# A change to a kernel

A Trainium2 kernel in Tile. Each change is traced through the code before it is run; then its result is given, and at the end why.

## The inputs

From the reference program:

~~~python
D_MODEL = 1024
BATCH = 1
SEQ = 512
DEPTH = 2
GRID_W = 64
CTX_LEN = 256
N_EVEN = (DEPTH + 1) // 2
N_ODD = DEPTH // 2
N_HEADS = 8
Q_LORA = 384
KV_LORA = 256
NOPE_DIM = 64
ROPE_DIM = 32
QK_DIM = NOPE_DIM + ROPE_DIM
V_DIM = 64
ROPE_THETA = 10000.0
Q_BLOCK = 128
CONV_CH = 512
CONV_W = 31
A_IN = Q_LORA + KV_LORA + ROPE_DIM + 2 * CONV_CH
MIX_WIDTH = N_HEADS * V_DIM + CONV_CH
SG_DIM = 2 * D_MODEL
CHUNK = 128
SG_GROUPS = 8
SG_CH = SG_DIM // SG_GROUPS
N_GROUPS = 4
EXPERTS_PER_GROUP = 8
N_EXPERTS = N_GROUPS * EXPERTS_PER_GROUP
TOP_K = 2
D_EXPERT = 256
kernel_name = "hybrid_mla_conformer_gmlp_hmoe_dit"
~~~

The reference program's inputs, by name, type and shape:

~~~text
x: float32 [1, 512, 1024]
c: float32 [1, 1024]
ctx: float32 [1, 256, 1024]
c_ctx: float32 [1024]
w_ada: float32 [2, 1024, 6144]
b_ada: float32 [2, 6144]
norm1_g: float32 [2, 1024]
norm2_g: float32 [2, 1024]
a_w_in: float32 [1, 1024, 1696]
a_q_norm_g: float32 [1, 384]
a_w_uq: float32 [1, 384, 768]
a_kv_norm_g: float32 [1, 256]
a_w_ukv: float32 [1, 256, 1024]
a_q_g: float32 [1, 96]
a_k_g: float32 [1, 96]
b_w_dw: float32 [1, 31, 512]
b_b_dw: float32 [1, 512]
b_ln_g: float32 [1, 512]
b_ln_b: float32 [1, 512]
ab_w_out: float32 [1, 1024, 1024]
c_w_in: float32 [1, 1024, 4096]
c_b_in: float32 [1, 4096]
c_ln_g: float32 [1, 2048]
c_ln_b: float32 [1, 2048]
c_w_s: float32 [1, 8, 128, 128]
c_b_s: float32 [1, 8, 128]
c_w_out: float32 [1, 2048, 1024]
moe_w_group: float32 [2, 1024, 4]
moe_b_group: float32 [2, 4]
moe_w_router: float32 [2, 4, 1024, 8]
moe_b_router: float32 [2, 4, 8]
moe_w_gate: float32 [2, 32, 1024, 256]
moe_w_up: float32 [2, 32, 1024, 256]
moe_w_down: float32 [2, 32, 256, 1024]
~~~

## The kernel

This version passes the check below. Parts that the changes do not touch are left out, as marked.

~~~python
import math
import numpy as np
from contextlib import ExitStack, contextmanager
import concourse.bass as bass
import concourse.tile as tile
from concourse import mybir
F32 = mybir.dt.float32
F32R = mybir.dt.float32r
BF16 = mybir.dt.bfloat16
I32 = mybir.dt.int32
AF = mybir.ActivationFunctionType
OP = mybir.AluOpType
AX = mybir.AxisListType
PSUM = bass.MemoryType.PSUM
DRAM = bass.MemoryType.DRAM
P = 128
D = 1024
NT = 4
BIG = 3.0e38
SLOT = 64
# ... lines 21 to 24 left out
def row_bc(ap, n):
    return bass.AP(tensor=ap.tensor, offset=ap.offset, ap=[[0, P], [1, n]])
class K:
    pass
class Later:
    def __init__(self):
        self.q, self.bg, self.rate, self.credit = [], [], 1.0, 0.0
# ... lines 32 to 35 left out
    def tick(self):
        for e in self.q:
            e[0] -= 1
        due = [e for e in self.q if e[0] <= 0]
        self.q = [e for e in self.q if e[0] > 0]
        for e in due:
# ... lines 42 to 56 left out
def rsqrt(k, dst, src, shape, tag):
    nc = k.nc
    y = k.small.tile(shape, F32, name="rs_y", tag="rsy" + tag)
    a = k.small.tile(shape, F32, name="rs_a", tag="rsa" + tag)
    yi = y.bitcast(I32)
    nc.vector.tensor_scalar(yi, src.bitcast(I32), 1, None, op0=OP.arith_shift_right)
    nc.vector.tensor_scalar(yi, yi, -1.0, float(0x5F3759DF), op0=OP.mult, op1=OP.add)
    for it in range(3):
        nc.vector.tensor_tensor(a, y, y, op=OP.mult)
        nc.vector.scalar_tensor_tensor(a, a, -0.5, src, op0=OP.mult, op1=OP.mult)
        nc.vector.scalar_tensor_tensor(dst if it == 2 else y, a, 1.5, y, op0=OP.add, op1=OP.mult)
def rms(k, dst, ss, width, shape, tag):
    nc = k.nc
    m = k.small.tile(shape, F32, name="rm_m", tag="rmm" + tag, bufs=2)
    y = k.small.tile(shape, F32, name="rm_y", tag="rmy" + tag, bufs=2)
    a = k.small.tile(shape, F32, name="rm_a", tag="rma" + tag, bufs=2)
    nc.scalar.activation(y, ss, AF.Sqrt, bias=k.eps6, scale=1.0 / width)
    nc.vector.tensor_scalar(m, ss, 1.0 / width, EPS, op0=OP.mult, op1=OP.add)
    nc.vector.reciprocal(y, y)
    nc.vector.tensor_tensor(a, y, y, op=OP.mult)
    nc.vector.scalar_tensor_tensor(a, a, -0.5, m, op0=OP.mult, op1=OP.mult)
    nc.vector.scalar_tensor_tensor(dst, a, 1.5, y, op0=OP.add, op1=OP.mult)
def logits_of(k, rows, wr, pl, c0):
    nc = k.nc
    t = k.work.tile([P, 4, P], F32, name="h2T", tag="w2", bufs=NW2)
    ps = bank(k, "ps_t")
    for c in range(4):
        nc.tensor.transpose(ps[:, c * P:(c + 1) * P], rows[:, c * P:(c + 1) * P], k.ident)
    nc.scalar.copy(t.rearrange("p a b -> p (a b)"), ps)
# ... lines 86 to 93 stand in the diff
        self.er = k.small.tile([P, 2, NT], F32, name="er", tag="er")
    def tile(self, i):
        k, v, sm = self.k, self.k.nc.vector, self.k.small
        g, e = self.lg[:, i, 0:4], self.lg[:, i, 4:36]
        mx, er = self.mx, self.er
        r4 = k.rio[:, 28:32]
        t4 = sm.tile([P, 4], F32, name="t4", tag="rt4", bufs=2)
        gr = sm.tile([P, 1], F32, name="gr", tag="rgr", bufs=2)
        t = sm.tile([P, 32], F32, name="t32", tag="rt32", bufs=2)
        em = sm.tile([P, 32], F32, name="em", tag="rem", bufs=2)
        v.tensor_reduce(mx[:, 0, i:i + 1], g, axis=AX.X, op=OP.max)
        v.scalar_tensor_tensor(t4, g, mx[:, 0, i:i + 1], r4, op0=OP.is_ge, op1=OP.mult)
        v.tensor_reduce(gr, t4, axis=AX.X, op=OP.max)
        v.tensor_scalar(t4, r4, gr, -BIG, op0=OP.not_equal, op1=OP.mult)
        v.tensor_tensor(em.rearrange("p (g x) -> p g x", g=4), e.rearrange("p (g x) -> p g x", g=4),
                        t4[:, :, None].to_broadcast([P, 4, 8]), op=OP.add)
        for c in range(2):
            m, r = mx[:, 1 + c, i:i + 1], er[:, c, i:i + 1]
            v.tensor_reduce(m, em, axis=AX.X, op=OP.max)
            v.scalar_tensor_tensor(t, em, m, k.rio, op0=OP.is_ge, op1=OP.mult)
            v.tensor_reduce(r, t, axis=AX.X, op=OP.max)
            v.tensor_scalar(self.EL[:, c, i], k.rio, r, None, op0=OP.is_equal)
            if c == 0:
                v.scalar_tensor_tensor(em, self.EL[:, 0, i], -BIG, em, op0=OP.mult, op1=OP.add)
            v.tensor_scalar(self.EL[:, 2 + c, i], k.rio, r, None, op0=OP.is_lt)
        for q in range(2):
            v.tensor_tensor(self.Eb[:, i, 32 * q:32 * q + 32], self.EL[:, 2 * q, i], self.EL[:, 2 * q + 1, i], op=OP.add)
    def end(self, res):
        k = self.k
        nc, v, sm = k.nc, k.nc.vector, k.small
# ... lines 124 to 133 left out
        tmp = k.work.tile([P, 2, 8, 32], F32, name="tmp", tag="w2", bufs=NW2)
        v.tensor_tensor(tmp[:, 0].rearrange("p (c t) e -> p c t e", c=2), E,
                        rk[:, 0:128].rearrange("p (t e) -> p t e", e=32)[:, None].to_broadcast([P, 2, NT, 32]), op=OP.mult)
        v.tensor_reduce(ro[:, 0], tmp[:, 0], axis=AX.X, op=OP.add)
# ... lines 138 to 142 left out
        R = [k.work.tile([P, 4, P], BF16, name="R", tag="w2", bufs=NW2) for _ in range(2)]
        io = lambda n, w: k.iota_bf[:, None, 0:w].to_broadcast([P, n, w])
        for a in range(2):
            v.tensor_tensor(B0[:, :, :, a], E.rearrange("p c t (e x) -> p (c t) e x", e=2)[:, :, :, 0],
                            k.tok[:, a][:, :, None].to_broadcast([P, 8, 2]), op=OP.mult)
        v.tensor_copy(fb[:, 0], ro[:, 0])
        v.tensor_tensor(R0, io(8, 64), fb[:, 0][:, :, None].to_broadcast([P, 8, 64]), op=OP.is_equal)
# ... lines 150 to 153 left out
        pin(v.tensor_tensor(tmp[:, 1], E.rearrange("p c t e -> p (c t) e"), pc[:, 32:64][:, None, :].to_broadcast([P, 8, 32]), op=OP.mult))
        v.tensor_reduce(ro[:, 1], tmp[:, 1], axis=AX.X, op=OP.add)
        it = sm.tile([P, 6, 8], I32, name="it", tag="it")
# ... lines 157 to 159 left out
        v.tensor_scalar(it[:, 4], it[:, 3], 127, None, op0=OP.bitwise_and)
# ... lines 161 to 163 left out
        with nc.allow_low_precision(reason="whole numbers under 512"):
            v.tensor_reduce(res.g0, p0[:, 0:2], axis=AX.X, op=OP.add)
        v.tensor_tensor(B[:, 1], k.iota[:, 0:8][:, None, :].to_broadcast([P, 8, 8]), ft[:, 1][:, :, None].to_broadcast([P, 8, 8]), op=OP.is_equal)
        for a in range(2):
            v.tensor_tensor(B[:, a], B[:, 1], k.tok[:, a][:, :, None].to_broadcast([P, 8, 8]), op=OP.mult)
        for c in range(2):
            v.tensor_tensor(R[c], io(4, P), fb[:, 1, 4 * c:4 * c + 4][:, :, None].to_broadcast([P, 4, P]), op=OP.is_equal)
        for q in range(8):
            nc.tensor.matmul(pp[:, 0:16], R[q // 4][:, q % 4], B[:, :, q], start=(q == 0), stop=(q == 7))
        with nc.allow_low_precision(reason="whole numbers under 512"):
            v.tensor_reduce(res.gi, pp[:, 0:16].rearrange("p (a n) -> p n a", a=2), axis=AX.X, op=OP.add)
        pin(v.tensor_copy(it[:, 0], ro[:, 0]))
        v.tensor_scalar(it[:, 1], it[:, 0], 63, None, op0=OP.bitwise_and)
        v.tensor_scalar(it[:, 2], it[:, 0], 6, 5, op0=OP.arith_shift_right, op1=OP.logical_shift_left)
        v.scalar_tensor_tensor(ft[:, 2], ft[:, 4], SLOT - 1024.0, it[:, 1], op0=OP.add, op1=OP.max)
        v.scalar_tensor_tensor(ft[:, 3], it[:, 2], 32.0, self.er.rearrange("p c t -> p (c t)"), op0=OP.add, op1=OP.subtract)
        self.cc = sm.tile([P, 64], F32, name="cc", tag="cc")
        v.tensor_copy(self.cc, pc[:, 0:64])
        self.ft = ft
    def starts(self, res):
        k, cc = self.k, self.cc
        v = k.nc.vector
        cm = k.small.tile([P, 16], F32, name="cm", tag="cm")
        for r in range(8):
            v.tensor_scalar(res.start[:, r], cc[:, 32:64], float(SLOT * r), 1024.0 - SLOT, op0=OP.add, op1=OP.min)
        v.tensor_tensor(cm, cc[:, 0:16], cc[:, 16:32], op=OP.max)
        v.tensor_copy(res.cnt[:, 0, :], cm)
        res.most = k.work.tile([P, 1], I32, name="most", tag="most")
        v.tensor_reduce(res.most, cm, axis=AX.X, op=OP.max)
        v.tensor_scalar(cc[:, 0:32], cc[:, 0:32], float(SLOT), None, op0=OP.is_gt)
        v.scalar_tensor_tensor(res.cnt[:, 2, :], cc[:, 16:32], 2.0, cc[:, 0:16], op0=OP.mult, op1=OP.add)
        v.tensor_scalar(cc[:, 0:16], cm, 2.0 * SLOT, None, op0=OP.is_gt)
        v.scalar_tensor_tensor(res.cnt[:, 3, :], res.cnt[:, 2, :], 3.0, cc[:, 0:16], op0=OP.is_equal, op1=OP.max)
        v.tensor_scalar(cm, cm, float(SLOT - 1), None, op0=OP.add)
        v.tensor_copy(res.cnt[:, 1, :], cm)
        v.tensor_scalar(res.cnt[:, 1, :], res.cnt[:, 1, :], 6, None, op0=OP.arith_shift_right)
        d = k.small.tile([P, 2, 16], F32, name="d", tag="rd")
        v.tensor_scalar(d[:, 0], res.cnt[:, 2, :], 2.0, None, op0=OP.is_equal)
# ... lines 202 to 204 left out
    def weights(self, res):
        k, mx = self.k, self.mx
        nc, v, sm = k.nc, k.nc.vector, k.small
# ... lines 208 to 213 left out
        self.S = k.work.tile([P, 2, 4, P], F32, name="S", tag="S")
        self.C = [k.work.tile([P, 4, 2, 64], F32, name="C", tag=f"C{c}") for c in range(2)]
        v.tensor_tensor(ex, self.lg[:, :, 0:4], mx[:, 0][:, :, None].to_broadcast([P, NT, 4]), op=OP.subtract)
# ... lines 217 to 220 left out
        for c in range(2):
            v.tensor_tensor(self.S[:, c], i2, self.ft[:, 2, 4 * c:4 * c + 4][:, :, None].to_broadcast([P, 4, P]), op=OP.is_equal)
        v.tensor_reduce(den, ex, axis=AX.X, op=OP.add)
# ... lines 224 to 226 left out
        v.tensor_tensor(w[:, 1], w[:, 0], dl, op=OP.mult)
    def columns(self, r):
        k = self.k
        v = k.nc.vector
        b = lambda a: a[:, :, None].to_broadcast([P, 4, 64])
        f = self.ft[:, 3]
        if r:
            f = k.small.tile([P, 8], F32, name="fr", tag="fr")
            v.tensor_scalar(f, self.ft[:, 3], -32.0 * r, None, op0=OP.add)
        for c, C in enumerate(self.C):
# ... lines 237 to 243 stand in the diff
def pair(j):
    return 8 * (j % 2) + j // 2
class Stream:
    def __init__(self, k, l):
        self.k, self.l, self.n, self.t, self.more = k, l, 0, {}, -1
    def emit(self, n=1, done=None):
        k, l = self.k, self.l
        for _ in range(n):
            if self.n == 96:
                return
            p, j = divmod(self.n, 6)
            self.n += 1
            p = pair(p)
            e = p + 16 * (j % 2)
            shape = [P, 4, 512] if j < 4 else [P, 2, D]
            if self.more == done:
                self.more = (self.n - 1) // 6
                t = k.work.tile(shape, F32, name="w", tag="more")
            else:
                t = W(k, shape, "w")
            if j < 4:
                k.nc.sync.dma_start(t, k.w_gu[l, e, j // 2])
            else:
                k.nc.sync.dma_start(t, k.w_down[l, e])
            self.t[p, j] = t
# ... lines 269 to 272 left out
def moe_bufs(k):
    m = K()
    ps = [k.psum.tile([P, 512], F32, name=f"mps{i}", tag=f"mps{i}", bufs=1) for i in range(8)]
    m.pg, m.ph, m.py, m.po = ps[0], ps[1], ps[2:4], ps[4:8]
    m.xT = k.work.tile([P, 8, P], F32, name="xT", tag="xT")
    m.mix = k.work.tile([P, D], F32, name="mix", tag="mix")
    m.xr = m.mix[:, 0:512].rearrange("p (c s) -> p c s", c=8)
    m.sg, m.h = m.mix[:, 512:768], m.mix[:, 768:1024]
    m.row = [k.work.tile([P, D], F32, name=f"row{i}", tag=f"y{i}") for i in range(2)]
    m.g2 = k.work.tile([P, D], F32, name="g2", tag="g2")
    m.hT = m.sg.rearrange("p (f s) -> p f s", f=2)
    m.xs = [W(k, [P, 2, D], "xs") for _ in range(4)]
    m.ic = k.small.tile([P, 2], I32, name="ic", tag="ic")
    m.t4 = k.small.tile([P, NT], F32, name="t4", tag="t4")
    m.tw = k.small.tile([P, 2, 2], F32, name="tw", tag="tw")
# ... lines 288 to 302 left out
class Outs:
    def __init__(self, oh, y):
        self.oh, self.y = oh, y
        self.left = ()
    def where(self, k, m, tok):
        eng = k.nc.vector
        eng.tensor_scalar(m.t4, k.noff, tok, None, op0=OP.add)
        eng.tensor_tensor(self.oh.rearrange("p (i t) -> p i t", i=NT), k.iota[:, None, :].to_broadcast([P, NT, P]),
                                m.t4[:, :, None].to_broadcast([P, NT, P]), op=OP.is_equal)
    def add(self, k, m, X, tiles):
        for i in tiles:
            for n in range(2):
                self.add_half(k, m, X, i, n)
    def sum_half(self, k, po, i, n, start=True, stop=True):
        for y in self.y:
            k.nc.tensor.matmul(po, self.oh[:, i * P:i * P + P], y[:, 512 * n:512 * n + 512],
                               start=start and y is self.y[0], stop=stop and y is self.y[-1])
    def add_half(self, k, m, X, i, n, side=SIDE):
        c = slice(512 * n, 512 * n + 512)
        po = m.po[(2 * i + n) % 4]
        if (i, n) in self.left:
            m.one.sum_half(k, po, i, n, stop=False)
        self.sum_half(k, po, i, n, (i, n) not in self.left)
        if (i, n) in side:
            k.nc.scalar.copy(m.tmp, po)
            k.nc.gpsimd.tensor_tensor(X[i][:, c], X[i][:, c], m.tmp, op=OP.add)
            return
        k.nc.vector.tensor_tensor(X[i][:, c], X[i][:, c], po, op=OP.add)
def weigh(k, m, py, w, s, c, hi, lo):
    nc = k.nc
    nc.vector.scalar_tensor_tensor(py[s], py[s], w[s], m.g2[s, c], op0=OP.mult, op1=OP.mult)
    nc.scalar.copy(hi, py[s])
    return lambda: nc.vector.tensor_tensor(lo, py[s], hi.bitcast(F32), op=OP.subtract)
def down(k, m, st, p):
    nc = k.nc
    for n in range(2):
        for f in range(2):
            for h in range(2):
                nc.tensor.matmul(m.py[n][64 * h:64 * h + 64, :], m.hT[:, f, 64 * h:64 * h + 64],
                                 st.dn(p, h, f)[:, 512 * n:512 * n + 512], start=(f == 0), stop=(f == 1))
def weighed(k, m, w, tok):
    m.one.where(k, m, tok)
    parts = []
    for n in range(2):
        c = slice(512 * n, 512 * n + 512)
# ... lines 348 to 354 stand in the diff
        for q, s in enumerate((a, b)):
            nc.tensor.matmul(m.ph[s, 256:512], m.xr[:, c], st.gu(p, h, c)[:, 256 * q:256 * q + 256], start=(c == 0), stop=(c == 7))
    nc.scalar.activation(m.sg[a], m.ph[a, 256:512], AF.Silu)
    nc.vector.tensor_tensor(m.h[a], m.sg[a], m.ph[b, 256:512], op=OP.mult)
    fill(0)
    turn(k, m, 64)
    fill(1)
# ... lines 362 to 367 stand in the diff
        c = slice(512 * q, 512 * q + 512)
        parts.append(weigh(k, m, m.py[1], w, s, c, m.two.y[0][s, c], m.two.y[0][o, c]))
    for low in parts:
        low()
def experts(k, l, m, st, res, rt, h2d, X, ahead, done):
    nc, tc = k.nc, k.tc
    def count(row, p, most):
        return nc.values_load(res.cnt[0:1, row, p:p + 1], min_val=0, max_val=most,
                              skip_runtime_bounds_check_because="counts of at most 512 tokens")
    PE = mybir.EngineType.PE
    def ahead_of(label, row, p, most, limit):
        c = nc.values_load(res.cnt[0:1, row, p:p + 1], engines=(PE,), min_val=0, max_val=most,
                           skip_runtime_bounds_check_because="counts of at most 512 tokens")
        tc.mark_branch_hint_location(label, hint=c > limit, engines=(PE,))
    def window(x, at, act=False):
        e = mybir.EngineType
        o = nc.values_load(at, engines=(e.Activation if act else e.DVE,), min_val=0, max_val=1024 - SLOT,
                           skip_runtime_bounds_check_because="starts of at most 960")
        for c in range(4):
            (nc.scalar.copy if act else nc.vector.tensor_copy)(x[:, 2 * c:2 * c + 2], m.xs[c][:, :, bass.ds(o, SLOT)])
    def windows(j):
        p = pair(j)
        for h in range(2):
            window(m.xT[:, :, 64 * h:64 * h + 64], res.start[0:1, 0, p + 16 * h:p + 16 * h + 1], True)
    w = k.work.tile([P, 2, D], F32, name="rows", tag="more")
    a, b = m.row[::-1]
    stage = [w[:, 0], w[:, 1], a, b, m.g2, a, b, m.g2, a]
    def gather(n):
        nc.gpsimd.indirect_dma_start(out=stage[n], out_offset=None, in_=h2d[:, :],
                                     in_offset=bass.IndirectOffsetOnAxis(ap=res.g0 if n == 0 else res.gi[:, n - 1:n], axis=0))
    def rows(n):
# ... lines 399 to 401 left out
            for c in range(4):
                nc.tensor.transpose(ps[:, c * P:c * P + P], g[:, (4 * b + c) * P:(4 * b + c + 1) * P], k.ident)
            for c in range(4):
                f = 4 * b + c
                d = m.xT[:, f] if n == 0 else m.xs[f // 2][:, f % 2, (n - 1) * P:n * P]
                ab = k.a2c[:, f:f + 1], k.shc[:, f:f + 1]
                if b:
                    nc.vector.tensor_scalar(d, ps[:, c * P:c * P + P], *ab, op0=OP.mult, op1=OP.add)
                else:
                    nc.scalar.activation(d, ps[:, c * P:c * P + P], AF.Identity, scale=ab[0], bias=ab[1])
# ... lines 412 to 425 stand in the diff
            if q == "w":
                rt.weights(res)
                nc.scalar.activation(m.t4[:, 0:1], k.eps6, AF.Silu)
            elif q == "c":
                rt.columns(0)
            elif q == "s":
                rt.starts(res)
            else:
                rounds()
        if n == 1:
            st.emit(1, -1)
        if 5 <= n + 3 < 9 and n + 3 >= NG:
            gather(n + 3)
        for q in FIRST.get(n, ""):
# ... lines 440 to 442 left out
                act(k, m)
            elif q == "t":
                turn(k, m)
            elif q == "d":
                ahead_of(f"few{l}_0", 0, pair(0), 512, SLOT)
                down(k, m, st, pair(0))
            else:
                windows(1)
    row_tile(k, l, 5, [m.g2])
    with tc.If(nc.values_load(res.most[0:1], min_val=0, max_val=512, skip_runtime_bounds_check_because="counts of at most 512 tokens") > 2 * SLOT):
# ... lines 453 to 474 stand in the diff
        window(m.xr, res.second[0:1, p:p + 1], True)
# ... lines 476 to 481 stand in the diff
            with tc.If(count(2, p, 3) == 2) as other:
                again(k, m, st, p, 1, *one(1, p + 16), fill)
            with other.Else():
                again(k, m, st, p, 0, *one(1, p), fill)
        def others(before, after):
            with tc.If(count(2, p, 3) == 3):
                window(m.xr, res.start[0:1, 1, p + 16:p + 17])
                again(k, m, st, p, 1, *one(1, p + 16), before)
                after()
            with tc.If(count(0, p, 512) > 2 * SLOT):
                nr = count(1, p, 8)
                with tc.For_i(2, nr, 1) as r:
                    for h in range(2):
                        at = bass.ds(r * 32 + p + 16 * h, 1)
                        nc.vector.tensor_copy(m.ic[:, h:h + 1], res.start.rearrange("p r e -> p (r e)")[:, at])
                        nc.vector.tensor_copy(m.tw[:, h, 0:1], res.w.rearrange("p r e -> p (r e)")[:, at])
                        nc.vector.tensor_copy(m.tw[:, h, 1:2], res.tok.rearrange("p r e -> p (r e)")[:, at])
                    for h in range(2):
                        window(m.xr, m.ic[0:1, h:h + 1])
                        again(k, m, st, p, h, m.tw[:, h, 0:1], m.tw[:, h, 1:2], before)
                        after()
        two = lambda: m.two.add(k, m, X, range(4))
        few = tc.If(count(0, p, 512) <= SLOT, preferred_fallthrough_block=False, label=f"few{l}_{j}")
        with few as more:
            if not last:
                first(j + 1, m.one)
            elif l == 1:
                for n, i in ends:
                    m.one.add_half(k, m, X, i, n, ())
                    done(i, n)
        with more.Else():
            if not last:
                def fill(q):
                    for i, n in FILL[q]:
                        m.one.add_half(k, m, X, i, n)
                ahead_of(f"both{l}_{j}", 3, p, 1, 0)
                second(fill)
                both = tc.If(count(3, p, 1) <= 0, preferred_fallthrough_block=False, label=f"both{l}_{j}")
                with both as rest:
                    pass
                with rest.Else():
                    for i, n in LEFT:
                        m.one.add_half(k, m, X, i, n)
                    nc.vector.tensor_scalar(m.one.oh, m.one.oh, 0.0, None, op0=OP.mult)
                    others(lambda q: m.two.add(k, m, X, (2 * q, 2 * q + 1)), lambda: None)
                m.two.left = LEFT
                first(j + 1, m.two)
                m.two.left = ()
            elif l == 0:
                second(lambda q: None)
                two()
                with tc.If(count(3, p, 1) > 0):
                    others(lambda q: None, two)
            else:
                with tc.If(count(3, p, 1) > 0) as rare:
                    second(lambda q: None)
                    two()
                    others(lambda q: None, two)
                    for n, i in ends:
                        m.one.add_half(k, m, X, i, n, ())
                        done(i, n)
                with rare.Else():
                    ps = m.po + [m.pg, m.py[0], m.ph]
                    def sums(q):
                        for e in range(4 * q, min(7, 4 * q + 4)):
                            m.one.sum_half(k, ps[e], ends[e][1], ends[e][0], stop=False)
                    second(sums)
                    for e, (n, i) in enumerate(ends):
                        c = slice(512 * n, 512 * n + 512)
                        if e == 7:
                            m.one.sum_half(k, ps[0], i, n, stop=False)
                        m.two.sum_half(k, ps[e % 7], i, n, start=False)
                        nc.vector.tensor_tensor(X[i][:, c], X[i][:, c], ps[e % 7], op=OP.add)
                        done(i, n)
        st.emit(6, j)
        if j == 14:
            ahead()
    if l == 0:
        nc.scalar.activation(m.t4[:, 0:1], k.eps6, AF.Sqrt)
        done(lambda i, n: m.one.add_half(k, m, X, i, n, SIDE0))
def W(k, shape, name, dt=F32):
    return k.big.tile(shape, dt, name=name, tag="W")
# ... lines 564 to 571 left out
def split(k, hi, lo, src, eng=None, pin=None):
    for i in (k.nc.scalar.copy(hi, src), (eng or k.nc.vector).tensor_tensor(lo, src, hi.bitcast(F32), op=OP.subtract)):
        if pin:
            pin(i)
def ada(k, l, g):
    nc = k.nc
    ps = bank(k, "ps_ada")
    for c in range(8):
        w = W(k, [P, 2048], "wada")
# ... lines 581 to 583 left out
        if c == 7 - ROWAHEAD:
            br = k.work.tile([P, 512], F32, name="brow", tag="w2", bufs=NW2)
            b = k.b_ada[l:l + 1, 2048 * g:2048 * g + 2048]
            nc.sync.dma_start(br, bass.AP(tensor=b.tensor, offset=b.offset, ap=[[512, 4], [0, 32], [1, 512]]))
            if g != 1:
                h = slice(64, P) if g == 0 else slice(0, 64)
                nr = k.work.tile([P, 512], F32, name="nrow", tag="w2", bufs=NW2)
                b = (k.norm2 if g else k.norm1)[l:l + 1, :]
                nc.sync.dma_start(nr[h], bass.AP(tensor=b.tensor, offset=b.offset, ap=[[512, 2], [0, 32], [1, 512]]))
        if c < 7:
            yield
# ... lines 595 to 597 left out
    else:
        nc.vector.scalar_tensor_tensor(sb, ps, k.ones2[:, g // 2:g // 2 + 1], br, op0=OP.add, op1=OP.add)
# ... lines 600 to 602 left out
    if g:
        for _ in range(COLWAIT):
            yield
# ... lines 606 to 611 left out
def row_tile(k, l, part, ts):
    n = D // len(ts)
    for j, t in enumerate(ts):
        k.nc.gpsimd.dma_start(t, k.rowd[l][part:part + 1, n * j:n * j + n].to_broadcast([P, n]))
def norm_rows(k, X, root=True):
    nc = k.nc
    n = len(X)
    ss = k.small.tile([P, n], F32, name="ss", tag=f"ss{n}")
    for i in range(n):
        jk = k.work.tile([P, D], BF16, name="jk", tag="w2", bufs=NW2)
        nc.scalar.activation(jk, X[i], AF.Square, accum_out=ss[:, i:i + 1])
    rs = k.small.tile([P, n], F32, name="rs", tag=f"rs{n}")
    if root:
        rms(k, rs, ss, D, [P, n], f"n{n}")
    else:
        nc.vector.tensor_scalar(ss, ss, 1.0 / D, EPS, op0=OP.mult, op1=OP.add)
# ... lines 628 to 630 left out
class Parts:
    def __init__(self, k, nk, n, name):
        self.n, self.per = n, 2048 // n
        nt = -(-nk // self.per)
        self.t = [[W(k, [P, self.per, n], name + "hl"[q], F32R) for _ in range(nt)] for q in range(2)]
# ... lines 636 to 651 left out
def load_raw(k, src, n, name):
    raw = W(k, [P, 2048 // n, n], name)
    k.nc.sync.dma_start(raw[:, 0:src.shape[1]], src)
    return raw
def load_parts(k, src, nk, n, name, eng=None, pin=None, got=None):
    per = 2048 // n
    out = Parts(k, nk, n, name)
    for q in range(0, nk, per):
        m = min(per, nk - q)
        j = q // per
        raw = got or load_raw(k, src[j], n, name)
# ... lines 663 to 667 left out
def rope(k, out, src, tmp, i, h):
    nc = k.nc
    cs = k.cs[:, i, 0:32][:, None, :].to_broadcast([P, h, 32])
    nc.gpsimd.tensor_tensor(out, src, cs, op=OP.mult)
    for a in range(2):
        sn = k.cs[:, i, 32 + 16 * a:48 + 16 * a][:, None, :].to_broadcast([P, h, 16])
        nc.gpsimd.tensor_tensor(tmp[:, :, 16 * a:16 * a + 16], src[:, :, 16 - 16 * a:32 - 16 * a], sn, op=OP.mult)
    nc.gpsimd.tensor_tensor(out, out, tmp, op=OP.add)
def head_rstd(k, ps, width, per, add, name, root=True):
# ... lines 677 to 680 left out
    ss = k.small.tile([P, 8], F32, name="hss", tag="hss", bufs=2)
    nc.vector.tensor_reduce(ss, sq[:, :, 0:width], axis=AX.X, op=OP.add)
    if add is not None:
        nc.vector.tensor_scalar(ss, ss, add, None, op0=OP.add)
    rs = k.small.tile([P, 8], F32, name="hrs", tag="hrs", bufs=2)
# ... lines 686 to 691 left out
def heads_T(k, tok, dst, gcol):
    nc = k.nc
    for b in range(2):
        ps = bank(k, "ps_hd")
        for h in range(4):
            nc.tensor.transpose(ps[0:QK, h * P:(h + 1) * P], tok[:, 4 * b + h, :], k.ident)
# ... lines 698 to 702 left out
def conv_steps(k, z, acc, ya):
    nc, pin = k.nc, k.tc.keep_in_program_order
    for m, j in enumerate([15] + [j for j in range(31) if j != 15]):
# ... lines 706 to 720 left out
        yield
    sm = [k.work.tile([P, 512], F32, name="csum", tag="w2", bufs=NW2) for _ in range(2)]
# ... lines 723 to 725 left out
    for _ in range(NY):
# ... lines 727 to 752 left out
def attention_mixer(k, x, ctx, extra, proj):
    nc, q = k.nc, k.q
    X = k.tiles(x, 4, "X")
# ... lines 756 to 792 left out
    w0 = Parts(k, 8, 512, "wab")
# ... lines 794 to 796 left out
    for t in range(4):
# ... lines 798 to 803 left out
        if t == 2:
            Ct = W(k, [P, 2, D], "C")
            nc.sync.dma_start(Ct, ctx.rearrange("(i p) d -> p i d", p=P))
            C = [Ct[:, 0], Ct[:, 1]]
# ... lines 808 to 830 left out
    k.tc.keep_in_program_order(nc.sync.dma_start(gains, bass.AP(tensor=k.rowp.tensor, offset=k.rowp.offset + ROWS, ap=[[0, P], [1, 640]])))
# ... lines 832 to 837 left out
    def latent(i):
        hp, r = (hx, i) if i < 4 else (hc, i - 4)
        jobs = [(384, 672, 2, gains[:, 384:640], kvT)] + ([(0, 384, 3, gains[:, 0:384], qT)] if i < 4 else [])
        st = k.small.tile([P, 4], F32, name="lst", tag="lst", bufs=3)
# ... lines 842 to 862 left out
        for m, (a, b, n, gain, dst) in enumerate(jobs):
            ps, t = ts[m]
            nc.vector.scalar_tensor_tensor(t[:, 0:n * P], ps[:, 0:n * P], st[:, 2 + m:3 + m], gain, op0=OP.mult, op1=OP.mult)
            def go(t=t, n=n, dst=dst):
                pt = bank(k, "ps_latT")
# ... lines 868 to 935 left out
def attend(k, qx, kx, kc, vt, y, extra, query, proj):
# ... lines 937 to 954 left out
    def values(u):
# ... lines 956 to 960 left out
        for a, b in ((0, 4), (4, 6)):
            pt = bank(k, "ps_pT")
            for c in range(a, b):
                nc.tensor.transpose(pt[:, (c - a) * P:(c - a + 1) * P], pr[:, c * P:(c + 1) * P], k.ident)
            src = pt[:, 0:(b - a) * P].rearrange("p (c t) -> p c t", c=b - a)
# ... lines 966 to 994 left out
class Gated:
    def __init__(self, k, X):
        self.k, self.X, self.h = k, X, {}
# ... lines 998 to 1008 left out
        st = k.small.tile([P, 2], F32, name="st1", tag="st1", bufs=2)
# ... lines 1010 to 1019 left out
def gmlp_mixer(k, gm, x2d, extra):
    nc, q, pin = k.nc, k.q, k.tc.keep_in_program_order
    X = gm.X
    def w_in(n, s, eng=None, pin=None, got=None):
        return load_parts(k, gm.cols(n, s), 8, 256, "wc", eng, pin, got)
    first, early = [w_in(4, 0, nc.gpsimd, pin, gm.raw[0]), None], gm.raw[1]
# ... lines 1026 to 1071 left out
    for n in range(4):
        def take(i, s, ps, br, n=n):
            d = v[n][:, i, 256 * s:256 * s + 256]
            nc.vector.tensor_tensor(d, ps, br, op=OP.add)
            def rest():
# ... lines 1077 to 1082 left out
        block(4 + n, take, None if n else first, None if n else start)
    rws = W(k, [P, 8, P], "rws")
    nc.sync.dma_start(rws, k.c_wsT)
    split(k, ws[:, 0], ws[:, 1], rws)
    vr = k.small.tile([P, 4], F32, name="vr", tag="vr")
# ... lines 1088 to 1092 left out
    for n in range(4):
        U = W(k, [P, 4, 512], "u")
# ... lines 1095 to 1128 left out
class Project:
    def __init__(self, k, w, n):
        self.k, self.w, self.n = k, w, n
        self.todo = [(s, j) for s in range(2) for j in range(n)]
        self.got = []
# ... lines 1134 to 1137 left out
    def run(self, T, finish, each, turn):
# ... lines 1139 to 1145 left out
        for s in range(2):
            acc = [bank2(k, "ps_o") for _ in range(2)]
# ... lines 1148 to 1171 left out
def finisher(k, l, g1, X1, logits, wr, rb, h2d, rt):
    nc = k.nc
    row_tile(k, l, 2, [g1])
    base = k.small.tile([P, 36], F32, name="lbase", tag="lbase")
    part = k.small.tile([P, 4, 36], F32, name="lpart", tag="lpart")
    st = k.small.tile([P, 4, 4], F32, name="st", tag="st")
# ... lines 1178 to 1183 left out
    def finish(i, s, ps):
        c = slice(512 * s, 512 * s + 512)
        t = k.work.tile([P, 512], F32, name="res", tag="w2", bufs=NW2)
# ... lines 1187 to 1189 left out
        if s:
            nc.vector.tensor_tensor(st[:, i, 2:3], st[:, i, 0:1], st[:, i, 1:2], op=OP.add)
            rms(k, st[:, i, 3:4], st[:, i, 2:3], D, [P, 1], "r")
        def go():
# ... lines 1194 to 1198 left out
            lg = logits[:, i, :]
            nc.vector.tensor_tensor(lg, pl[:, :36], part[:, i], op=OP.add)
            nc.vector.scalar_tensor_tensor(lg, lg, st[:, i, 3:4], base, op0=OP.mult, op1=OP.add)
            k.q.push(LATE, lambda: rt.tile(i))
        def row():
            for h in range(2):
                r = k.work.tile([P, 512], F32, name="row", tag="w2", bufs=NW2)
# ... lines 1206 to 1208 left out
        if s:
            k.q.push(3, row)
# ... lines 1211 to 1239 left out
def body(tc, nc, x, ctx, cc, w_ada, w_ada0, b_ada, norm1, norm2, w_ab, w_glu, w_lat, w_uq, w_ukv, ab_w_out, c_w_in, c_b_in, c_lng, c_lnb, c_wsT,
# ... lines 1241 to 1244 left out
    k.const = es.enter_context(tc.tile_pool(name="const", bufs=1))
    k.small = es.enter_context(tc.tile_pool(name="small", bufs=1))
    k.big = es.enter_context(tc.tile_pool(name="big", bufs=NSLOT))
    @contextmanager
    def phase(name):
        with tc.tile_pool(name=name, bufs=1, reuse_waits="tile") as pool, \
             tc.tile_pool(name=name + "_ps", bufs=4, space=PSUM, reuse_waits="tile") as ps:
            k.work, k.psum = pool, ps
            yield
    dr = es.enter_context(tc.tile_pool(name="dr", bufs=1, space=DRAM))
# ... lines 1255 to 1259 left out
    cst = k.const
    k.rowp = rowp
    def tiles(src, n, name):
        t = [W(k, [P, 2, D], name) for _ in range(n // 2)]
        for j in range(n // 2):
            nc.sync.dma_start(t[j], src[256 * j:256 * j + 256].rearrange("(i p) d -> p i d", p=P))
# ... lines 1266 to 1268 left out
    ccs = cst.tile([P, 8, 2], F32, name="ccs")
    nc.sync.dma_start(ccs, cc)
    ct = cst.tile([P, const.shape[1]], F32, name="ct")
    nc.sync.dma_start(ct, const)
    cl = cst.tile([P, cols.shape[1]], F32, name="cl")
    nc.sync.dma_start(cl, cols)
    rp = cst.tile([P, ROWS], F32, name="rp")
    nc.sync.dma_start(rp, row_bc(rowp, ROWS))
    k.ident, k.iota = ct[:, 0:128], ct[:, 256:384]
    k.tok1 = ct[:, 384:392]
    k.tok = ct[:, 694:710].rearrange("p (a q) -> p a q", a=2)
    k.sel, k.ones2 = ct[:, 392:400], ct[:, 400:402]
# ... lines 1281 to 1283 left out
    k.tri_bf = cst.tile([P, P], BF16, name="tri")
# ... lines 1285 to 1288 left out
    k.iota_bf = cst.tile([P, P], BF16, name="iota_bf")
    nc.vector.tensor_copy(k.iota_bf, k.iota)
    k.ones_bf = cst.tile([P, P], BF16, name="ones")
    nc.vector.memset(k.ones_bf, 1.0)
    k.avg = cst.tile([P, 1], F32, name="avg")
    nc.vector.memset(k.avg, 1.0 / 512)
    k.eps5 = cst.tile([P, 1], F32, name="eps5")
    nc.vector.memset(k.eps5, 1e-5)
    k.eps6 = cst.tile([P, 1], F32, name="eps6")
# ... lines 1298 to 1312 left out
    k.sc = cst.tile([P, 8, 32], F32, name="sc")
    nc.gpsimd.memset(k.sc, 0.0)
    nc.scalar.activation(k.sc[:, :, 0:2], ccs, AF.Silu)
    k.mod = cst.tile([P, 2, 8, 2], F32, name="mod")
    k.shc, k.a2c = [cst.tile([P, 8], F32, name=n) for n in ("shc", "a2c")]
    k.q = Later()
    k.rowd = [dr.tile([6, D], F32, name=f"rowd{l}") for l in range(2)]
    h2d = dr.tile([512, D], F32, name="h2d")
    res = K()
    res.cnt = cst.tile([P, 4, 16], I32, name="cnt")
    res.start = cst.tile([P, 8, 32], I32, name="start")
    res.second = cst.tile([P, 16], I32, name="second")
    res.gi = cst.tile([P, 8], I32, name="gi")
    res.g0 = cst.tile([P, 1], I32, name="g0")
# ... lines 1327 to 1332 stand in the diff
        pin(nc.sync.dma_start(wr, w_r[l].rearrange("(k p) f -> p k f", p=P)))
        lg = k.small.tile([P, NT, 36], F32, name="lg", tag="lg")
        return wr, lg, rp[:, 192 + 36 * l:228 + 36 * l]
    def moe(l, st, rt, X, ahead, done):
        st.emit(NPRE - st.n)
        m = moe_bufs(k)
        with tc.manual_schedule():
            experts(k, l, m, st, res, rt, h2d, X, ahead, done)
    k.rtag = ("t3", 4)
    with phase("mix0"):
        def extra():
# ... lines 1344 to 1349 stand in the diff
        for _ in ex:
            pass
        proj.fetch()
# ... lines 1353 to 1359 stand in the diff
            st.emit(PRE0[2 * s + n])
            if s == 0 and n == 0:
                shift()
        proj.run(T, fin, each, 3)
        k.q.flush()
        rt.end(res)
    with phase("moe0"):
        def done(add):
            for i in range(4):
                for n in range(2):
                    add(i, n)
# ... lines 1371 to 1373 left out
        moe(0, st, rt, X1, gm.ahead, done)
    x2d = dr.tile([512, D], F32, name="x2d")
    k.rtag = ("ln", 1)
    with phase("mix1"):
        def extra():
            for g in (1, 2):
                yield from ada(k, 1, g)
                yield
        ex = extra()
        proj = Project(k, c_w_out, 4)
        T = gmlp_mixer(k, gm, x2d, ex)
        proj.fetch()
        for _ in ex:
            pass
# ... lines 1388 to 1394 stand in the diff
            if s == 0 and n == 2:
                shift()
        proj.run(T, fin, each, 1)
        k.q.flush()
        rt.end(res)
    with phase("moe1"):
        def done(i, n):
            c = slice(512 * n, 512 * n + 512)
            nc.sync.dma_start(out[i * P:(i + 1) * P, c], X2[i][:, c])
        moe(1, st, rt, X2, lambda: None, done)
    es.close()
def by_partition(w):
    *lead, r, n = w.shape
    return np.moveaxis(w.reshape(*lead, r // P, P, n), -2, -3)
def pieces(w, r, c):
    a, b = w.shape[0] // r, w.shape[1] // c
    return by_partition(w.reshape(a, r, b, c).transpose(2, 0, 1, 3))
def arrange(i):
    f = {n: np.asarray(v) for n, v in i.items()}
    a = {}
    a["x"] = f["x"].reshape(512, D)
    a["ctx"] = f["ctx"].reshape(256, D)
    a["cc"] = np.stack([f["c"].reshape(8, P).T, f["c_ctx"].reshape(8, P).T], -1)
    a["w_ada"] = f["w_ada"].reshape(2, 8, P, 3, 2048).transpose(0, 3, 1, 2, 4)
    a["w_ada0"] = pieces(f["w_ada"][0][:, 0:2048], D, 256)
# ... lines 1420 to 1426 left out
    a["c_w_in"], a["c_b_in"], a["c_lng"], a["c_lnb"] = pieces(f["c_w_in"][0], D, 256), f["c_b_in"], f["c_ln_g"], f["c_ln_b"]
    a["c_wsT"] = f["c_w_s"][0].transpose(2, 0, 1)
    a["c_w_out"] = pieces(f["c_w_out"][0], 512, 512)
    a["w_r"] = np.concatenate([f["moe_w_group"], f["moe_w_router"].transpose(0, 2, 1, 3).reshape(2, D, 32)], -1)
    gu = [f[n].reshape(2, 32, 2, 4, P, 256).transpose(0, 1, 2, 4, 3, 5) for n in ("moe_w_gate", "moe_w_up")]
    a["w_gu"] = np.concatenate(gu, -1)
    a["w_down"] = by_partition(f["moe_w_down"].reshape(2, 32, 256, D))
    def padded(v):
        return np.concatenate([v, np.ones(P - v.shape[0], v.dtype)])[:, None]
# ... lines 1436 to 1450 left out
    tok = p[:, None] + 1 + 128 * np.tile(np.arange(4), 2)
    sel = np.stack([p == 32 * j + s for s in range(2) for j in range(4)] + [p >= 64, p < 64], -1)
    a["const"] = np.concatenate([np.eye(P), np.triu(np.ones((P, P)), 1), np.tile(p, (P, 1)), tok, sel, cs, np.tile(-128 * np.arange(4), (P, 1)), np.tile(32 - np.arange(32), (P, 1)),
                                 np.tile(p[:, None], (1, 8)), np.tile(128 * (np.arange(8) % 4), (P, 1))], 1).astype(np.float32)
    return {n: np.ascontiguousarray(v) for n, v in a.items()}
def kernel(**inputs):
# ... lines 1457 to 1460 left out
    aps = {n: nc.dram_tensor(f"in_{n}_dram", a.shape, mybir.dt.from_np(a.dtype), kind="ExternalInput").ap()
           for n, a in arrays.items()}
    out = nc.dram_tensor("out_0_dram", (512, D), F32, kind="ExternalOutput").ap()
# ... lines 1464 to 1466 left out
    return r.results[0]["out_0_dram"].reshape(1, 512, D)
~~~

## The check

Each version is built for the chip and then run in the instruction-level simulator with its race detector on. The run must end, and the outputs must be finite and agree with the reference within bounds. A version can fail by a data race, a semaphore race, a deadlock, NaN or inf, wrong values, a read of memory that it has not written, or a refusal by the build. The simulator fills memory that was never written with NaN and refuses most reads of bytes that still belong to an earlier tile. Tile gives a tile its slot at its first write; tiles of one tag take their slots in the order in which the code first writes them, while other ready work may be reordered; a deadlock over slots is found when the kernel is built.

## Change 1, to the kernel above

~~~diff
--- before.py
+++ after.py
@@ -86,8 +86,8 @@
     for c in range(4):
         nc.tensor.matmul(pl[:, :36], t[:, c, :], wr[:, c0 + c, :], start=(c == 0), stop=(c == 3))
 class Route:
-    def __init__(self, k, logits):
-        self.k, self.lg = k, logits
+    def __init__(self, k, logits, rows):
+        self.k, self.lg, self.rows = k, logits, rows
         self.EL = k.work.tile([P, 4, NT, 32], F32, name="EL", tag=k.rtag[0], bufs=k.rtag[1])
         self.Eb = k.small.tile([P, NT, 64], BF16, name="Eb", tag="Eb")
         self.mx = k.small.tile([P, 3, NT], F32, name="mx", tag="mx")
@@ -237,7 +237,7 @@
             s = slice(4 * c, 4 * c + 4)
             v.tensor_tensor(C[:, :, 0], k.iota[:, None, 0:64].to_broadcast([P, 4, 64]), b(f[:, s]), op=OP.is_equal)
             v.tensor_tensor(C[:, :, 1], C[:, :, 0], b(self.w[:, s]), op=OP.mult)
-            v.tensor_tensor(C[:, :, 0], C[:, :, 0], b(k.tok1[:, s]), op=OP.mult)
+            v.tensor_tensor(C[:, :, 0], C[:, :, 0], b(self.rows[:, s]), op=OP.mult)
     def rounds(self, pt):
         for q in range(8):
             self.k.nc.tensor.matmul(pt, self.S[:, q // 4, q % 4], self.C[q // 4][:, q % 4].rearrange("p a e -> p (a e)"), start=(q == 0), stop=(q == 7))
@@ -348,7 +348,7 @@
         parts.append(weigh(k, m, m.py[n], w, slice(0, P), c, *(y[:, c] for y in m.one.y)))
     for low in parts:
         low()
-def again(k, m, st, p, h, w, tok, fill):
+def hidden(k, m, st, p, h, fill):
     nc = k.nc
     a, b = slice(0, 64), slice(64, P)
     for c in range(8):
@@ -362,6 +362,9 @@
     for f in range(2):
         for q, s in enumerate((a, b)):
             nc.tensor.matmul(m.py[1][s, :], m.hT[:, f, 0:64], st.dn(p, h, f)[:, 512 * q:512 * q + 512], start=(f == 0), stop=(f == 1))
+def again(k, m, st, p, h, w, tok, fill):
+    hidden(k, m, st, p, h, fill)
+    a, b = slice(0, 64), slice(64, P)
     m.two.where(k, m, tok)
     parts = []
     for q, (s, o) in enumerate(((a, b), (b, a))):
@@ -412,14 +415,34 @@
     for n in range(NG):
         gather(n)
     pt = m.po[3][:, 0:P]
+    sent = l == 1
     def rounds():
         rt.rounds(pt)
         for h in range(2):
             s = slice(64 * h, 64 * h + 64)
             nc.vector.tensor_scalar(res.tok0[s], pt[s, 16 * h:16 * h + 16], -1.0, None, op0=OP.add)
             nc.vector.tensor_copy(res.w0[s], pt[s, 64 + 16 * h:80 + 16 * h])
-        nc.vector.tensor_scalar(res.tok[:, 1], pt[:, 32:64], -1.0, None, op0=OP.add)
+        if sent:
+            places(res.tok0, 1.0, 0.0)
+        places_of(1, 1, pt[:, 32:64])
         nc.vector.tensor_copy(res.w[:, 1], pt[:, 96:128])
+    def places(t, a, b):
+        v, n = nc.vector, t.shape[1]
+        e = rt.cc[:, 0:n]
+        v.tensor_scalar(e, t, -1.0, k.far, op0=OP.is_equal, op1=OP.mult)
+        v.tensor_tensor(t, t, e, op=OP.add)
+        i = k.small.tile([P, 4], I32, name="pi", tag="pi")[:, 0:n // 16]
+        for q in range(n // 16):
+            v.tensor_copy(i[:, q:q + 1], t[:, 16 * q + 15:16 * q + 16])
+        v.tensor_scalar(i, i, 511, None, op0=OP.bitwise_and)
+        v.tensor_scalar(t, t, a, b, op0=OP.mult, op1=OP.add)
+        for q in range(n // 16):
+            v.tensor_copy(t[:, 16 * q + 15:16 * q + 16], i[:, q:q + 1])
+    def places_of(r, n, src):
+        t = res.tok[:, r:r + n].rearrange("p r e -> p (r e)")
+        nc.vector.tensor_scalar(t, src, -1.0, None, op0=OP.add)
+        if sent:
+            places(t, 2.0, k.ones2[:, 0:1])
     for n in range(9):
         rows(n)
         for q in AUX.get(n, ""):
@@ -453,22 +476,55 @@
         for r in (2, 4, 6):
             rt.columns(r)
             rt.rounds(pt)
-            nc.vector.tensor_scalar(res.tok[:, r:r + 2].rearrange("p r e -> p (r e)"), pt[:, 0:64], -1.0, None, op0=OP.add)
+            places_of(r, 2, pt[:, 0:64])
             nc.vector.tensor_copy(res.w[:, r:r + 2].rearrange("p r e -> p (r e)"), pt[:, 64:128])
     tile = lambda shape, tag: k.work.tile(shape, F32R, name="o" + tag, tag=tag)
-    m.one = Outs(tile([P, 512], "oh"), [tile([P, D], f"y{i}") for i in range(2)])
-    m.two = Outs(tile([P, 512], "C0"), [tile([P, D], "S")])
-    m.tmp = k.work.tile([P, 512], F32, name="tmp", tag="C1")
+    def outs():
+        m.one = Outs(tile([P, 512], "oh"), [tile([P, D], f"y{i}") for i in range(2)])
+        m.two = Outs(tile([P, 512], "C0"), [tile([P, D], "S")])
+        m.tmp = k.work.tile([P, 512], F32, name="tmp", tag="C1")
+    if sent:
+        ys = [k.work.tile([P, D], F32, name="ys", tag=f"y{i}") for i in range(2)]
+        yx = k.work.tile([P, D], F32, name="yx", tag="S")[:, 0:512]
+    else:
+        outs()
+    def send(n, row, y):
+        ix = k.small.tile([P, 1], I32, name="ix", tag="ix", bufs=3)
+        nc.vector.tensor_copy(ix, row)
+        nc.gpsimd.indirect_dma_start(out=k.yd[:, :] if n == D else k.yd.rearrange("r (h d) -> (r h) d", h=2), in_=y, in_offset=None,
+                                     out_offset=bass.IndirectOffsetOnAxis(ap=ix, axis=0), bounds_check=1024 * (D // n) - 1, oob_is_err=False)
+    def once(j, p):
+        y = ys[j % 2]
+        for n in range(2):
+            c = slice(512 * n, 512 * n + 512)
+            nc.vector.scalar_tensor_tensor(y[:, c], m.py[n], res.w0[:, p:p + 1], m.g2[:, c], op0=OP.mult, op1=OP.mult)
+        send(D, res.tok0[:, p:p + 1], y)
+    def more_of(p, h, w, row):
+        hidden(k, m, st, p, h, lambda q: None)
+        for q in range(2):
+            s, c = slice(64 * q, 64 * q + 64), slice(512 * q, 512 * q + 512)
+            nc.vector.scalar_tensor_tensor(yx[s], m.py[1][s], w[s], m.g2[s, c], op0=OP.mult, op1=OP.mult)
+        send(512, row, yx)
     def first(j, due):
         ahead_of(f"few{l}_{j}", 0, pair(j), 512, SLOT)
         gate_up(k, m, st, pair(j), range(8))
         act(k, m)
-        due.add(k, m, X, (0, 1))
+        if due:
+            due.add(k, m, X, (0, 1))
         turn(k, m)
         if j < 15:
             windows(j + 1)
-        due.add(k, m, X, (2, 3))
+        if due:
+            due.add(k, m, X, (2, 3))
     ends = [(n, i) for n in range(2) for i in range(4)]
+    def summed():
+        for i in range(4):
+            t = W(k, [P, 2, D], "yt")
+            nc.sync.dma_start(t, k.yd.rearrange("(c t p) d -> t p c d", c=2, p=P)[i])
+            for n in range(2):
+                c = slice(512 * n, 512 * n + 512)
+                for a in range(2):
+                    nc.vector.tensor_tensor(X[i][:, c], X[i][:, c], t[:, a, c], op=OP.add)
     for j in range(16):
         p = pair(j)
         last = j == 15
@@ -476,6 +532,39 @@
         ahead_of(f"few{l}_{j}", 0, p, 512, SLOT)
         if j:
             down(k, m, st, p)
+        if sent and not last:
+            once(j, p)
+            few = tc.If(count(0, p, 512) <= SLOT, preferred_fallthrough_block=False, label=f"few{l}_{j}")
+            with few as more:
+                first(j + 1, None)
+            with more.Else():
+                ahead_of(f"both{l}_{j}", 3, p, 1, 0)
+                with tc.If(count(2, p, 3) == 2) as other:
+                    more_of(p, 1, res.w[:, 1, p + 16:p + 17], res.tok[:, 1, p + 16:p + 17])
+                with other.Else():
+                    more_of(p, 0, res.w[:, 1, p:p + 1], res.tok[:, 1, p:p + 1])
+                both = tc.If(count(3, p, 1) <= 0, preferred_fallthrough_block=False, label=f"both{l}_{j}")
+                with both as rest:
+                    pass
+                with rest.Else():
+                    with tc.If(count(2, p, 3) == 3):
+                        window(m.xr, res.start[0:1, 1, p + 16:p + 17])
+                        more_of(p, 1, res.w[:, 1, p + 16:p + 17], res.tok[:, 1, p + 16:p + 17])
+                    with tc.If(count(0, p, 512) > 2 * SLOT):
+                        with tc.For_i(2, count(1, p, 8), 1) as r:
+                            for h in range(2):
+                                at = bass.ds(r * 32 + p + 16 * h, 1)
+                                for b, t in ((m.ic[:, h:h + 1], res.start), (m.tw[:, h, 0:1], res.w), (m.tw[:, h, 1:2], res.tok)):
+                                    nc.vector.tensor_copy(b, t.rearrange("p r e -> p (r e)")[:, at])
+                            for h in range(2):
+                                window(m.xr, m.ic[0:1, h:h + 1])
+                                more_of(p, h, m.tw[:, h, 0:1], m.tw[:, h, 1:2])
+                first(j + 1, None)
+            st.emit(6, j)
+            continue
+        if sent:
+            outs()
+            summed()
         weighed(k, m, res.w0[:, p:p + 1], res.tok0[:, p:p + 1])
         one = lambda r, e: (res.w[:, r, e:e + 1], res.tok[:, r, e:e + 1])
         def second(fill):
@@ -1327,6 +1416,12 @@
     res.tok0 = cst.tile([P, 16], F32, name="tok0")
     res.w0 = cst.tile([P, 16], F32, name="w0")
     res.tok = cst.tile([P, 8, 32], F32, name="tok")
+    k.yd = dr.tile([1024, D], F32, name="yd")
+    k.tok2 = cst.tile([P, 8], F32, name="tok2")
+    for c in range(2):
+        nc.vector.tensor_scalar(k.tok2[:, 4 * c:4 * c + 4], k.tok1[:, 4 * c:4 * c + 4], 512.0 * c, None, op0=OP.add)
+    k.far = cst.tile([P, 1], F32, name="far")
+    nc.vector.tensor_scalar(k.far, k.tok1[:, 0:1], 8192.0, None, op0=OP.add)
     res.w = cst.tile([P, 8, 32], F32, name="rw")
     def router(l):
         wr = k.work.tile([P, 8, 36], F32, name="wr", tag="wr")
@@ -1344,6 +1439,11 @@
             for l, g in ((0, 1), (0, 2), (1, 0)):
                 yield from ada(k, l, g)
                 yield
+            z = W(k, [P, 2, D], "zero")
+            nc.gpsimd.memset(z, 0.0)
+            for q in range(4):
+                nc.sync.dma_start(k.yd[256 * q:256 * q + 256].rearrange("(i p) d -> p i d", p=P), z)
+            yield
         ex = extra()
         proj = Project(k, ab_w_out, 2)
         T = attention_mixer(k, x, ctx, ex, proj)
@@ -1353,7 +1453,7 @@
         X1 = tiles(x, 4, "X1")
         wr, lg, rb = router(0)
         st = Stream(k, 0)
-        rt = Route(k, lg)
+        rt = Route(k, lg, k.tok1)
         g1 = k.work.tile([P, 2, 6, P], F32, name="g1", tag="PT", bufs=2).rearrange("p a b c -> p (a b c)")[:, 0:D]
         fin, shift = finisher(k, 0, g1, X1, lg, wr, rb, h2d, rt)
         def each(s, n):
@@ -1388,7 +1488,7 @@
         X2 = tiles(x2d, 4, "X2")
         wr, lg, rb = router(1)
         st = Stream(k, 1)
-        rt = Route(k, lg)
+        rt = Route(k, lg, k.tok2)
         fin, shift = finisher(k, 1, k.work.tile([P, D], F32, name="g1", tag="vs", bufs=3), X2, lg, wr, rb, h2d, rt)
         def each(s, n):
             st.emit(PRE1[4 * s + n])
~~~

### Trace

**Step 1. The hunks in order.**
1. `Route` takes `rows`, a [P,8] table.
2. `columns` multiplies by `self.rows` instead of `k.tok1`.
3. `again` is split into `hidden` (matmuls into `m.ph` and `m.py[1]`) plus the rest.
4. `rounds` gains `places` and `places_of`. These touch `rt.cc`, `res.tok0`, `res.tok`, and a new small tag `pi`.
5. Rounds 2 to 7 use `places_of`. `outs()` is deferred for layer 1. New tiles are `ys` (tags y0, y1), `yx` (tag S), `ix` (3 buffers) and `yt` (tag W). `send`, `once`, `more_of` and `summed` are added, and `first` accepts `None`.
6. Layer 1 with j < 15 takes a new path ending in `continue`. At j = 15, `outs()` and `summed()` run first.
7. New: `k.yd` [1024, D] in DRAM, `k.tok2`, `k.far`.
8. `yd` is zeroed through a W tile in mix0's `extra`.
9. Layer 0 passes `k.tok1` and layer 1 passes `k.tok2`.

**Step 2. Row numbers.** `tok1` is p+1+128t, repeated for both choices. `tok2` adds 512c on columns 4c to 4c+3, and `columns` slices `s = slice(4*c, 4*c+4)`, so choice c of a token yields 512c+token+1. After the -1.0 the row is 0 to 1023, and an empty slot is -1. Each row belongs to one (token, choice), so no valid index repeats within a scatter. The Trainium skill's DMA page requires unique indices within one DMA, and this keeps them so.

**Step 3. Empty slots.** `far` is p+8193. For t = -1, `e` is p+8193 and t becomes p+8192. `send(D,...)` has bound 1024·1-1 = 1023, so the row is skipped. In half-row form the index is 2(p+8192)+h, above the bound of 2047. A valid one reaches at most 2·1023+1 = 2047. `oob_is_err=False` makes a skipped row legal.

**Step 4. Which half does a partition send?** In `hidden`, partitions 0-63 of `m.py[1]` hold columns 0-511 and 64-127 hold 512-1023. `more_of` scales `yx[s]` with `m.g2[s, c]` the same way. `ones2[:,0]` is `p >= 64`, so the index is 2·row+0 below and 2·row+1 above. The view `r (h d) -> (r h) d` agrees. The tokens must repeat on both halves, and the old `again` relied on that as well, because it wrote hi at `[s, c]` and lo at `[o, c]` under one `oh`.

**Step 5. Column 15.** pair(15) = 8+7 = 15, so the last experts are 15 and 31. `places` saves columns 16q+15 as ints, masks with 511 and restores them after scaling: n = 16 gives one column, 32 gives two, 64 gives four, and `pi` is [P,4]. A real entry gives 512c+token & 511 = token. An empty entry gives (p+8192)&511 = p, no longer -1, so its one-hot row is live. Does that add garbage? The weight there is a sum over no match, 0, and `weigh` multiplies a finite `py` by it, so zero is added.

**Step 6. `rt.cc` as scratch.** `e = rt.cc[:, 0:n]`, n at most 64, fits [P,64]. `starts` reads `cc[:,0:64]`, so a `rounds` call before it in layer 1 would corrupt the counts. `AUX` and `FIRST` are in unprinted lines. What shows is the chain of tests w, c, s, then rounds, and that windows need `res.start` early. The later `places_of` calls come after the `If` on `res.most`, which `starts` made. The order inside `AUX` stays open.

**Step 7. Is `m.xr` loaded for `more_of`?** The new branch calls it with no window beforehand. The printed line `window(m.xr, res.second[0:1, p:p + 1], True)` stands in the loop body directly after `last = j == 15`, before the new block. It runs for every j. Further rounds load their own window. This closes.

**Step 8. `once` and PSUM.** At j = 0 the down projection came from `rows`' "d" step, and later trips call `down` first. `once` reads both `m.py` banks over 128 partitions, one PSUM input per Vector instruction, and writes all of `ys[j % 2]`. `hidden` then overwrites `m.py[1]`, a tracked write after read. j = 0 uses ys[0], j = 7 ys[1], j = 14 ys[0]; the write at j = 2 follows the completed scatter of j = 0.

**Step 9. Slots.** `ys` takes y0/y1 after `m.row`, whose gathers and transposes are earlier in program order. `yx` takes tag S after `rt.S`, last read by `rounds`; both are 4096 bytes per partition. It is first written in a branch, and all its uses are in branches ahead of the `m.two` tile allocated at j = 15. `ys` and `yx` have no reader after j = 14, so the `outs()` tiles can follow. Nothing uses `m.one` earlier, since `first(j + 1, None)` skips `due`.

**Step 10. W slots in `summed`.** Four `yt` tiles of 8192 bytes. The stream has 96 pieces; 15 calls of six plus the preload have issued all of them. Pair 14's six pieces have their last reader in trip 14, before `yt`. Each `yt` ends at its own Vector adds, so no cycle appears.

**Step 11. DRAM ordering.** The zeroing DMAs, scatters and `summed` reads all name tile `k.yd`, each scatter over its whole range. Queue order would not suffice; the Trainium skill's DMA page says a dependent DMA must wait on the earlier one's completion semaphore. The framework derives those waits from the overlapping accesses. The `yt` read goes through sync and the scatters through GpSimd, so this is a tracked cross-queue wait.

**Step 12. Does every row hold data?** Experts 0-14 and 16-30 write rows in the first window, the second window or the loop. Rows routed to 15 and 31 stay zero from mix0: 4 × 256 rows from `z`, fully memset. Those experts are added by the old matmul path. `"(c t p) d -> t p c d"` at [i] gives rows 512c+128i+p, which is X[i].

**Step 13. Zero tile in mix0.** `z` is one W tile, written by GpSimd and read by four sync DMAs, then free. It waits only on earlier slot users. The exact calls of `extra` are not printed.

**Step 14. Layer 0.** `sent` is false, so `places_of` only subtracts 1, `outs()` runs at once, and `due` is an object, hence true. `again` redefines `a, b` after `hidden`. `ahead` at j = 14 is skipped only in layer 1, where it is `lambda: None`.

**Step 15. Weighing.** No printed line produces a fault. The riskiest new access is the scatter and later read of `k.yd`, closed by tracking over the one DRAM tile and by the zeroing in mix0. What remains is the unprinted order of `starts` against `rounds` (wrong values if reversed) and a scatter inside a dynamic loop. The forecast is a pass.

Verdict before the run: it passes the check (chance of passing: 75 in 100).

### Result

The version passed the check. It also gave the right result on a Trainium2 chip.

## Why change 1 passed

A near version produced NaN or inf:

~~~text
NonfiniteError: yd_105 has 39936 nan elements, 15.234375%
~~~

From that version to this one:

~~~diff
--- before.py
+++ after.py
@@ -1440,4 +1440,9 @@
                 yield from ada(k, l, g)
                 yield
+            z = W(k, [P, 2, D], "zero")
+            nc.gpsimd.memset(z, 0.0)
+            for q in range(4):
+                nc.sync.dma_start(k.yd[256 * q:256 * q + 256].rearrange("(i p) d -> p i d", p=P), z)
+            yield
         ex = extra()
         proj = Project(k, ab_w_out, 2)
~~~

The layer 1 path fills `k.yd` only for trips 0 to 14: `once` and `more_of` send the rows of experts 0-14 and 16-30. Trip 15 takes the old path (`if sent and not last:`), so (token, choice) rows routed to experts 15 and 31 are never scattered. `summed` still reads every row, since `"(c t p) d -> t p c d"` gives 2 × 128 rows for each `i` and adds both planes into `X[i]`. Those rows must hold zero.

The line that keeps this right is `nc.gpsimd.memset(z, 0.0)`, followed by four DMAs of 256 rows, which cover all 1024 rows before any scatter.

The near version differs only by those lines. Its message counts 39936 NaN elements as 15.234375%, so the access held 262144 elements, which is 256 rows of 1024. That matches one `yt` read in `summed`. 39936 / 1024 is exactly 39 whole rows, likely the ones routed to experts 15 and 31; the message does not name the reader or the experts. The deciding rule comes from the check: memory never written holds NaN. The zeros are needed on the chip too, because no other printed line writes those rows before `summed` adds them into `X[i]`. No chip run of the near version is shown.

The trace in hindsight. The forecast was right. Step 12 decided it: it found that rows routed to 15 and 31 are never sent and that `z` supplies their zeros over 4 × 256 rows. 

Step 6 left the order of `starts` against `rounds` open because the `AUX` lines are not printed; the correct outputs settle that no harmful overwrite of `rt.cc` occurs. Step 10 rested on the unprinted `NPRE` and slot count, and it did not count the position 15 pieces, still needed after `summed`; the build passed, so the slots suffice. Step 13 left open where the mixer calls `extra`, but the printed `for _ in ex:` drains it. Step 11 relied on tracking across the scatters, which the run supports.

To carry over. When a kernel scatters results into a DRAM buffer and later reads all of it, list the rows that no scatter covers, including work left on another path, and find the write that gives them a value before the read.
